# A change to a kernel

A Trainium2 kernel in raw Bass. Each change is traced through the code before it is run; then its result is given, and at the end why.

## The inputs

From the reference program:

~~~python
D_MODEL = 1024
BATCH = 1
SEQ = 256
DEPTH = 2
DEC_BATCH = 8
DEC_SEQ = 1
PAST_LEN = 2048
PAGE_SIZE = 128
N_HEADS = 16
HEAD_DIM = 64
WINDOWS = (128, 512, 2048)
DILATIONS = (1, 4, 16)
N_DGROUPS = 3
BAND = 128
N_BUCKETS = 32
MAX_DISTANCE = 2048
POOL_WINDOWS = (2, 4, 8, 16)
POOL_CH = D_MODEL // 4
POOL_STATE = max(POOL_WINDOWS) - 1
N_EGROUPS = 4
EXPERTS_PER_GROUP = 4
N_EXPERTS = N_EGROUPS * EXPERTS_PER_GROUP
TOP_K = 2
D_EXPERT = D_MODEL // 2
MOE_BLOCK = 1024
N_ATT = (DEPTH + 1) // 2
N_POOL = DEPTH // 2
RMS_EPS = 1e-6
NEG = -1e30
kernel_name = 'hybrid_dilated_pool_hmoe_step'
_drawn_inputs = setup_inputs
def setup_inputs(seed: int = 0) -> dict:
    key = jax.random.key(seed)
    ks = jax.random.split(key, 24)
    def nrm(k, shape, s=1.0):
        return s * jax.random.normal(k, shape, jnp.float32)
    def gain(k, shape):
        return 1.0 + 0.02 * jax.random.normal(k, shape, jnp.float32)
    qkv_cols = N_DGROUPS * 3 * N_HEADS * HEAD_DIM
    hd = N_HEADS * HEAD_DIM
    return {
        'x_prompt': nrm(ks[0], (BATCH, SEQ, D_MODEL)),
        'x_sample': nrm(ks[1], (DEC_BATCH, DEC_SEQ, D_MODEL)),
        'cache_kv_w128': nrm(ks[2], (N_ATT, DEC_BATCH, min(WINDOWS[0], PAST_LEN), 2, N_HEADS, HEAD_DIM)),
        'cache_kv_w512': nrm(ks[3], (N_ATT, DEC_BATCH, min(WINDOWS[1], PAST_LEN), 2, N_HEADS, HEAD_DIM)),
        'cache_kv_w2048': nrm(ks[4], (N_ATT, DEC_BATCH, min(WINDOWS[2], PAST_LEN), 2, N_HEADS, HEAD_DIM)),
        'state_pool': nrm(ks[5], (N_POOL, DEC_BATCH, POOL_STATE, D_MODEL)),
        'w_qkv': nrm(ks[6], (N_ATT, D_MODEL, qkv_cols), D_MODEL ** -0.5),
        'q_norm': gain(ks[7], (N_ATT, N_DGROUPS, HEAD_DIM)),
        'k_norm': gain(ks[8], (N_ATT, N_DGROUPS, HEAD_DIM)),
        'w_o': nrm(ks[9], (N_ATT, hd, D_MODEL), hd ** -0.5),
        'rel_bias': nrm(ks[10], (N_BUCKETS, N_DGROUPS * N_HEADS), 0.1),
        'attn_norm': gain(ks[11], (N_ATT, D_MODEL)),
        'pool_norm': gain(ks[12], (N_POOL, D_MODEL)),
        'pool_w': nrm(ks[13], (N_POOL, len(POOL_WINDOWS), POOL_CH, POOL_CH), POOL_CH ** -0.5),
        'pool_b': nrm(ks[14], (N_POOL, D_MODEL), 0.01),
        'pool_scale': gain(ks[15], (N_POOL, D_MODEL)),
        'ffn_norm': gain(ks[16], (DEPTH, D_MODEL)),
        'router_group_w': nrm(ks[17], (DEPTH, D_MODEL, N_EGROUPS), D_MODEL ** -0.5),
        'router_group_b': nrm(ks[18], (DEPTH, N_EGROUPS), 0.01),
        'router_expert_w': nrm(ks[19], (DEPTH, D_MODEL, N_EXPERTS), D_MODEL ** -0.5),
        'router_expert_b': nrm(ks[20], (DEPTH, N_EXPERTS), 0.01),
        'w_gate': nrm(ks[21], (DEPTH, N_EXPERTS, D_MODEL, D_EXPERT), D_MODEL ** -0.5),
        'w_up': nrm(ks[22], (DEPTH, N_EXPERTS, D_MODEL, D_EXPERT), D_MODEL ** -0.5),
        'w_down': nrm(ks[23], (DEPTH, N_EXPERTS, D_EXPERT, D_MODEL), D_EXPERT ** -0.5),
    }
def setup_inputs(seed=0):
    import zlib
    import numpy as np
    out = dict(_drawn_inputs(seed))
    spreads = {}
    factors = {'q_norm': 3.537,
     'k_norm': 3.595,
     'attn_norm': 2.818,
     'pool_b': 4.857,
     'pool_scale': 11.793,
     'router_expert_b': 19.989,
     'pool_norm': 2.909,
     'ffn_norm': 5.045,
     'router_group_b': 8.0}
    for name, (base, spread) in spreads.items():
        noise = np.random.default_rng([zlib.crc32(name.encode()), seed]).standard_normal(out[name].shape)
        drawn = base * np.exp(spread * noise) if base else spread * noise
        out[name] = __import__('jax').numpy.asarray(drawn.astype(out[name].dtype))
    for name, factor in factors.items():
        out[name] = (out[name] * factor).astype(out[name].dtype)
    return out
~~~

## The kernel

This version passes the check below. Parts that the changes do not touch are left out, as marked.

~~~python
from contextlib import ExitStack
import concourse.bass as bass
from concourse import mybir
# ... lines 4 to 9 stand in the diff
DILATIONS = (1, 4, 16)
WINDOWS = (128, 512, 2048)
POOL_WINDOWS = (2, 4, 8, 16)
NEG = -1e30
RMS_EPS = 1e-6
class Chain:
    def __init__(self, eng, sem):
        self.eng, self.sem, self.base, self.k, self.i, self.per = eng, sem, 0, 0, 0, 0
    def __call__(self, instruction):
        instruction.then_inc(self.sem, 1)
        self.k += 1
        self.eng.wait_ge(self.sem, self.i * self.per + (self.base + self.k))
    def enter(self, i, per, first=0):
        self.base += self.k - first * per
        self.k, self.i, self.per = 0, i, per
    def leave(self, end):
        assert self.k == self.per, (self.k, self.per)
        self.base += end * self.per
        self.k, self.i, self.per = 0, 0, 0
# ... lines 29 to 35 stand in the diff
    T = SEQ + NS
    KT = D // P
    G = len(WINDOWS)
    NB, GH = rel_bias.shape
    H = GH // G
    HD = D // H
    PAIRS = H // 2
    BH = NS * H
    NE = w_gate.shape[1]
    FT = w_gate.shape[3] // P
    NG = router_group_w.shape[2]
    EPG = NE // NG
    NR = NG + NE
    LAYERS = w_gate.shape[0]
    STATE = state_pool.shape[2]
# ... lines 51 to 53 left out
    TPC = CW // P
    NZ = 3 * KT
    NQK = 2 * KT
    CHUNKS = G * NZ // TPC
# ... lines 58 to 63 stand in the diff
    with ExitStack() as ctx:
        def sb(name, shape):
            return ctx.enter_context(nc.sbuf_tensor(name, shape, F32))
        def sem(name):
            return ctx.enter_context(nc.semaphore(name))
        ring_lo = sb("ring_lo", [P, 4 * SLOT])
        hT = sb("hT", [P, KT, T])
        uT = sb("uT", [P, KT, T])
        oT = uT
        region_a = sb("region_a", [P, G * 2 * KT * T + 2 * G * D])
        scratch = sb("scratch", [P, 10752])
        ident = sb("ident", [P, P])
        ones = sb("ones", [P, P])
# ... lines 77 to 83 left out
        tab = sb("tab", [NB + 1, GH])
        tabrep = sb("tabrep", [NB, G, NS, H])
        same_batch = sb("same_batch", [BH, NS])
        rank = sb("rank", [P, NE])
        wr = sb("wr", [P, LAYERS, KT, NR])
# ... lines 89 to 94 stand in the diff
            return region_a[:, (s - 4) * SLOT:(s - 3) * SLOT]
        qk = region_a[:, 0:G * 2 * KT * T].rearrange("p (g w k t) -> p g w k t", g=G, w=2, k=KT)
        v_tok = region_a[:, G * 2 * KT * T:].rearrange("p (b g c) -> p b g c", b=2, g=G)
        def cut(start, shape, region=scratch):
            n = 1
            for s in shape:
                n *= s
            assert start + n <= region.shape[1], (start, n)
            names = "abcd"[:len(shape)]
            v = region[:, start:start + n]
            if len(shape) > 1:
                v = v.rearrange(f"p ({' '.join(names)}) -> p {' '.join(names)}",
                                **{c: s for c, s in zip(names, shape)})
            return v
# ... lines 109 to 127 left out
        v_new = cut(7296, (G, D))
        o_new = cut(10368, (KT, NS, 2))
        q_st = cut(0, (2, G, SEQ))
        k_st = cut(1536, (2, G, SEQ))
        v_st = cut(3072, (2, 2, G * P))
# ... lines 133 to 146 stand in the diff
        pw = cut(A0, (KT, D // 4), region_a)
        inv_count = cut(A0 + 2048, (4, SEQ), region_a)
        state = cut(A0 + 3072, (D,), region_a)
# ... lines 150 to 152 left out
        pool_tok = cut(A0 + 7328, (D,), region_a)
        ybuf = cut(A0 + 8352, (2, T), region_a)
# ... lines 155 to 161 stand in the diff
        bias_copied, bias_stored = sem("bias_copied"), sem("bias_stored")
        x_turned, h_filled = sem("x_turned"), sem("h_filled")
        squares_ready, sums_ready = sem("squares_ready"), sem("sums_ready")
        root_ready, u_ready = sem("root_ready"), sem("u_ready")
        z_ready, zsq_ready, zsum_ready = sem("z_ready"), sem("zsq_ready"), sem("zsum_ready")
        zroot_ready, zn_ready, zn_kept = sem("zroot_ready"), sem("zn_ready"), sem("zn_kept")
        z_turned, z_stored, tokens_sent = sem("z_turned"), sem("z_stored"), sem("tokens_sent")
        q_rep_landed = [sem(f"q_rep_landed{n}") for n in range(3)]
        qk_new_landed, v_new_landed = sem("qk_new_landed"), sem("v_new_landed")
        prod_ready, s_keys_ready, s_turned = sem("prod_ready"), sem("s_keys_ready"), sem("s_turned")
        s_rows_ready, s_exp_ready, p_ready = sem("s_rows_ready"), sem("s_exp_ready"), sem("p_ready")
        p_turned, p_keys_ready = sem("p_turned"), sem("p_keys_ready")
        pv_s_ready, sample_done = sem("pv_s_ready"), sem("sample_done")
        staged = sem("staged")
        bias_landed = [sem(f"bias_landed{n}") for n in range(2)]
        scores_ready, biased, exps_ready = sem("scores_ready"), sem("biased"), sem("exps_ready")
        inv_ready, probs_ready, pt_ready = sem("inv_ready"), sem("probs_ready"), sem("pt_ready")
# ... lines 179 to 189 stand in the diff
        y_turned, y_ready, y_sent = sem("y_turned"), sem("y_ready"), sem("y_sent")
        block = ctx.enter_context(nc.Block())
# ... lines 192 to 197 left out
        RING_WO = RING_KV + 4
# ... lines 199 to 204 left out
        SLOTS = ((2, 3, 4), (5, 0, 1))
        FIRST_USES = (RING_WO + 1, RING_WO + 1, RING_WO, 0, 0, 0)
# ... lines 207 to 211 left out
        def norm_root(act_e, n, h_done, count):
            act_e.wait_ge(h_done, count)
            nc.scalar.activation(sq[:, :, :], hT[:], ACT.Square).then_inc(squares_ready, 1)
            act_e.wait_ge(sums_ready, n + 1)
            nc.scalar.activation(rstd[:, 0, :], bank[7][:, 0:T], ACT.Sqrt, bias=epsc[:, 0:1], scale=1.0 / D).then_inc(root_ready, 1)
        def norm_apply(dve, chain, n, gain):
            dve.wait_ge(root_ready, n + 1)
            chain(nc.vector.reciprocal(rstd[:, 1, :], rstd[:, 0, :]))
            for k in range(KT):
# ... lines 221 to 230 stand in the diff
                for c in range(3):
# ... lines 232 to 237 stand in the diff
                        if w == 0 and half == 0:
                            sp.wait_ge(z_ready, G * NZ)
                        elif (w, half) < (1, 1):
                            sp.wait_ge(prod_ready, ((w * 2 + half - 1) * G + g + 1) * HALF)
# ... lines 242 to 247 stand in the diff
                             w_o[0].rearrange("(s k p) n -> s p k n", p=P, s=2)[s]).then_inc(ring_full[s], 16)
            def expert(e, odd, what):
                s = SLOTS[odd][what]
                src = expert_w[what]
                src = src[e] if isinstance(e, int) else src[ds(e, 1)].rearrange("a p k f -> p (a k) f")
                sp.dma_start(slot(s).rearrange("p (k f) -> p k f", k=FT if what == 2 else KT), src).then_inc(ring_full[s], 16)
            expert(0, 0, 0)
            expert(0, 0, 1)
            sp.wait_ge(bias_stored, 16)
            sp.wait_ge(sample_done, 1)
            def bias_load(h, b):
                sp.dma_start(bias_t[:, b], bass.AP(tensor=bias_dram.tensor, offset=h * (G * BV),
                                                   ap=[[1, P], [BV, G], [1, SEQ]])).then_inc(bias_landed[b], 16)
            for b in range(2):
# ... lines 262 to 283 stand in the diff
                    sp.dma_start(y_prompt[0, b * P:(b + 1) * P, :], y_tok[:, b, :]).then_inc(y_sent, 16)
# ... lines 285 to 305 stand in the diff
                    nc.gpsimd.tensor_copy(qk[:, g, n // KT, n % KT, :], zn[:, n % 4, :]).then_inc(zn_kept, 1)
                pool.wait_ge(z_stored, (g + 1) * NZ)
                dst = kv_p[g][0, 0].rearrange("t w h e -> t w (h e)")
                if g == 0:
                    pool.dma_start(dst[:, 0, :], k_tok[1]).then_inc(tokens_sent, 16)
                    for a in range(2):
                        pool.dma_start(dst[a * HD:(a + 1) * HD, 1, :], v_tok[a * HD:(a + 1) * HD, 1, g, :]).then_inc(tokens_sent, 16)
                else:
                    for b in range(2):
                        pool.dma_start(dst[b * P:(b + 1) * P, 0, :], k_tok[b]).then_inc(tokens_sent, 16)
# ... lines 316 to 344 left out
            with pool.Fori(1, H // 4 - 1) as i:
                for s in range(4):
# ... lines 347 to 358 stand in the diff
            dma(ident[:], c_ident).then_inc(consts_landed, 16)
            dma(bucket_p[0:NB + 1, :, :], c_bucket_prompt).then_inc(consts_landed, 16)
# ... lines 361 to 367 stand in the diff
            for w, v in enumerate((q_norm, k_norm)):
                for g in range(G):
                    for t in range(2):
                        dma(vec_rows[QK_G + 2 * g + w:QK_G + 2 * g + w + 1, t * HD:(t + 1) * HD], v[0, g:g + 1, :]).then_inc(vecs_landed, 16)
            for layer in range(LAYERS):
                dma(wr[:, layer, :, 0:NG], router_group_w[layer].rearrange("(k p) g -> p k g", p=P)).then_inc(consts_landed, 16)
                dma(wr[:, layer, :, NG:], router_expert_w[layer].rearrange("(k p) g -> p k g", p=P)).then_inc(consts_landed, 16)
            dma(brow[:, :, 0:NG], router_group_b.rearrange("(a l) g -> a l g", a=1)).then_inc(consts_landed, 16)
            dma(brow[:, :, NG:], router_expert_b.rearrange("(a l) g -> a l g", a=1)).then_inc(consts_landed, 16)
# ... lines 377 to 381 left out
            with ac.Fori(0, G) as g:
                for s in range(NZ + 4):
# ... lines 384 to 393 left out
                    if s >= 4:
                        n = s - 4
                        what, k = n // KT, n % KT
                        at = slice(k * P, (k + 1) * P)
                        src = bank[4 + n % 2]
# ... lines 399 to 451 left out
            ac.wait_ge(staged, 3 * PAIRS)
            dma(pw, pool_w[0].rearrange("g (k p) f -> p (g k) f", p=P)).then_inc(pool_landed, 16)
            for gi in range(4):
                dma(inv_count[:, gi, :], c_inv_count[gi:gi + 1, :].to_broadcast([P, SEQ])).then_inc(pool_landed, 16)
            dma(state[0:NS * STATE], state_pool[0].rearrange("b s c -> (b s) c")).then_inc(pool_landed, 16)
# ... lines 457 to 479 stand in the diff
            chain = Chain(dve, dve_own)
            vec = nc.vector
            vec.memset(ones[:], 1.0)
# ... lines 483 to 495 left out
            for k in range(KT):
                dve.wait_ge(x_turned, k + 1)
                vec.tensor_copy(hT[:, k, :], bank[k % 4][:, 0:T]).then_inc(h_filled, 1)
            dve.wait_ge(bias_made, 1)
# ... lines 500 to 506 stand in the diff
            with dve.Fori(0, G) as g:
                chain.enter(g, NQK + 1)
                chain(vec.tensor_copy(gains[:], vecs[:, ds(g * 2 + QK_G, 2)]))
# ... lines 510 to 526 left out
            for m in range(NS * G):
# ... lines 528 to 533 left out
                at = (half * HALF + b) * H
                last = vec.tensor_reduce(out=s_keys[:, g, at:at + H], in_=prod[:, m % 2, :].rearrange("p (h e) -> p h e", e=HD),
                                         axis=AX_X, op=ALU.add)
# ... lines 537 to 593 left out
            for m in range(KT):
                dve.wait_ge(wo_ready, m + 1)
                vec.tensor_tensor(hT[:, m, :], bank[m % 2][:, 0:T], hT[:, m, :], ALU.add).then_inc(wo_added, 1)
            def wide(v, n):
                return v.to_broadcast([P, 3, n])
# ... lines 599 to 604 stand in the diff
                chain(vec.tensor_copy(logits[0:NS, 2, :], bank[6][0:NS, 2 * NR:3 * NR]))
                gmax = r[0][:, :, 0:1]
                chain(vec.tensor_reduce(out=gmax, in_=lg, axis=AX_X, op=ALU.max))
# ... lines 608 to 630 left out
                dve.wait_ge(router_exp, 2 * layer + 2)
                chain(vec.tensor_reduce(out=r[11][:, :, 0:1], in_=r[1][:, :, 0:NG], axis=AX_X, op=ALU.add))
                chain(vec.tensor_scalar(r[13][:, :, 0:1], r[12][:, :, 0:1], 1.0, None, ALU.add))
# ... lines 634 to 655 stand in the diff
            norm_apply(dve, chain, 2, POOL_G)
# ... lines 657 to 659 left out
            for gi, win in enumerate(POOL_WINDOWS):
                u2 = uT[:, 2 * gi:2 * gi + 2, 0:SEQ]
                chain(vec.tensor_copy(ext[:, 0, :, PAD:], u2))
                at, sh = 0, 1
                while sh < win:
                    chain(vec.tensor_tensor(ext[:, 1 - at, :, PAD:], ext[:, at, :, PAD:], ext[:, at, :, PAD - sh:PAD + SEQ - sh], ALU.add))
                    at, sh = 1 - at, sh * 2
# ... lines 667 to 679 left out
            for m in range(KT):
# ... lines 681 to 683 left out
                vec.tensor_tensor(hT[:, m, :], hT[:, m, :], ybuf[:, m % 2, :], ALU.add).then_inc(pool_y_added, 1)
# ... lines 685 to 691 left out
                    vec.tensor_copy(y_tok[0:n, b, a * 512:(a + 1) * 512], bank[2 * b + a][0:n, :]).then_inc(y_ready, 1)
# ... lines 693 to 699 stand in the diff
            pe.wait_ge(x_landed, 32)
            for k in range(KT):
# ... lines 702 to 705 left out
                nc.tensor.transpose(bank[k % 4][:, SEQ:T], x_tok[0:NS, 2, k * P:(k + 1) * P], ident[0:NS, 0:NS]).then_inc(x_turned, 1)
# ... lines 707 to 712 left out
            with pe.Fori(0, G) as g:
                for s in range(NZ + 3):
                    if s < NZ:
# ... lines 716 to 721 left out
                        at = s % TPC * P
# ... lines 723 to 731 left out
                    if s >= 3:
# ... lines 733 to 736 left out
                        dst = bank[4 + n % 2]
# ... lines 738 to 743 left out
            for g in range(G):
                at = g * (P + 1)
# ... lines 746 to 759 left out
            for half in range(2):
                for g in range(G):
                    pe.wait_ge(ring_full[g], 16 * (RING_KV + 2 + half + 1))
                for b4 in range(HALF):
                    b = half * HALF + b4
                    for j in range(KT):
                        at = (j * NS + b) * 2
# ... lines 767 to 770 left out
            def step(i, s, live, behind):
                h = i * 4 + s
                if live:
# ... lines 774 to 779 left out
                    for g in range(G):
                        at = g % 2 * SEQ
# ... lines 782 to 818 left out
            def router(layer, n_norm):
                pe.wait_ge(u_ready, n_norm + 1)
                for b in range(3):
                    n = P if b < 2 else NS
                    out = bank[6][0:n, b * NR:(b + 1) * NR]
                    for k in range(KT):
# ... lines 825 to 864 stand in the diff
            norm_sums(pe, 2)
            pe.wait_ge(pool_landed, 16 * 7)
            for k in range(KT):
                last = mm(bank[0][:, k * NS:(k + 1) * NS], state[0:NS * STATE, k * P:(k + 1) * P], state_sum[0:NS * STATE, k // 2, :], start=True, stop=True)
# ... lines 869 to 874 left out
            for m in range(KT):
# ... lines 876 to 879 left out
                for ct in range(2):
                    last = mm(bank[1 + m % 2][:, 0:T], pw[:, 2 * gi + ct, ft * P:(ft + 1) * P], pool_z[:, 2 * gi + ct, :], start=(ct == 0), stop=(ct == 1))
                last.then_inc(pool_y_ready, 1)
# ... lines 883 to 889 stand in the diff
                    last = nc.tensor.transpose(bank[2 * b + k // 4][0:n, k % 4 * P:(k % 4 + 1) * P], hT[:, k, b * P:b * P + n], ident[:])
                    if k % 4 == 3:
                        last.then_inc(y_turned, 1)
def constants():
    import math
    import numpy as np
    n_buckets, max_distance, seq, ns = 32, 2048, 256, 8
# ... lines 897 to 905 left out
    for g, (w, d) in enumerate(zip(WINDOWS, DILATIONS)):
        ok = (dist >= 0) & (dist <= w) & (dist % d == 0)
        bp[bucket(np.maximum(dist, 0))[ok], g, np.nonzero(ok)[0]] = one
        bp[n_buckets, g, ~ok] = one
    bs = np.zeros((3, n_buckets, P + 1), np.float32)
# ... lines 911 to 917 stand in the diff
    for gi, w in enumerate(POOL_WINDOWS):
# ... lines 919 to 925 stand in the diff
_OUTS = [(1, 256, 1024), (8, 1, 1024), (1, 1, 128, 2, 16, 64), (1, 1, 256, 2, 16, 64), (1, 1, 256, 2, 16, 64),
         (1, 1, 15, 1024), (1, 8, 128, 2, 16, 64), (1, 8, 512, 2, 16, 64), (1, 8, 2048, 2, 16, 64), (1, 8, 15, 1024)]
def kernel(**inputs):
# ... lines 929 to 935 left out
    for name, a in given:
        arrays[f"in_{name}_dram"] = a
        args.append(nc.dram_tensor(f"in_{name}_dram", a.shape, _mybir.dt.from_np(a.dtype), kind="ExternalInput").ap())
    for i, shape in enumerate(_OUTS):
        args.append(nc.dram_tensor(f"out_{i}_dram", shape, _mybir.dt.float32, kind="ExternalOutput").ap())
# ... lines 941 to 943 left out
~~~

## The check

Each version is built for the chip and then run in the instruction-level simulator with its race detector on. The run must end, and the outputs must be finite and agree with the reference within bounds. A version can fail by a data race, a semaphore race, a deadlock, NaN or inf, wrong values, a read of memory that it has not written, or a refusal by the build. The simulator fills memory that was never written with NaN and refuses most reads of bytes that still belong to an earlier tile. The race detector takes semaphore waits and drains, with what follows from them, as order. Queue order serves between TensorE's matmuls and transposes, except in the row-tile case below; on another engine it does not order a compute instruction's write after an earlier compute instruction's read, whatever the distance. It also counts as data races, when nothing orders them, two engines on one PSUM bank and 32-partition quadrant, reads included; two matmuls from different row tiles of one tiling mode into one bank and quadrant; and two Pool instructions in which different Q7 cores both read or both write the same 16 partitions, the cores being counted from each operand's start partition. A wait on an engine's compute instruction covers its earlier compute instructions. Most reads of SBUF or PSUM bytes last written under another tensor's name are refused, padding included.

## Change 1, to the kernel above

~~~diff
--- before.py
+++ after.py
@@ -4,6 +4,7 @@
 ALU = mybir.AluOpType
 ACT = mybir.ActivationFunctionType
 F32 = mybir.dt.float32
+I32 = mybir.dt.int32
 AX_X = mybir.AxisListType.X
 ds = bass.ds
 P = 128
@@ -29,7 +30,7 @@
 def build(nc, x_prompt, x_sample, cache_w128, cache_w512, cache_w2048, state_pool, w_qkv, q_norm,
           k_norm, w_o, rel_bias, attn_norm, pool_norm, pool_w, pool_b, pool_scale, ffn_norm,
           router_group_w, router_group_b, router_expert_w, router_expert_b, w_gate, w_up, w_down,
-          c_ident, c_bucket_prompt, c_bucket_sample, c_same_batch, c_rank, c_inv_count, c_state_sum,
+          c_ident, c_bucket_prompt, c_bucket_sample, c_same_batch, c_rank, c_inv_count, c_state_sum, c_tri,
           y_prompt, y_sample, kv128_p, kv512_p, kv2048_p, pool_p, kv128_s, kv512_s, kv2048_s, pool_s):
     _, SEQ, D = x_prompt.shape
     NS = x_sample.shape[0]
@@ -58,6 +59,9 @@
     caches = (cache_w128, cache_w512, cache_w2048)
     kv_p, kv_s = (kv128_p, kv512_p, kv2048_p), (kv128_s, kv512_s, kv2048_s)
     HALF = NS // 2
+    CAP = 64
+    NP = NE // 2
+    MAX_ROUNDS = LAYERS * NP * -(-T // CAP)
     assert SEQ == 2 * P and BH == P and KT * P == D and LAYERS == 2 and NZ // TPC == 6
     qkvs_dram = nc.dram_tensor("qkv_of_samples", [NS, G, 3, D], F32, kind="Internal").ap()
     bias_dram = nc.dram_tensor("bias_by_distance", [H, G, BV], F32, kind="Internal").ap()
@@ -89,6 +93,10 @@
         brow = sb("brow", [1, LAYERS, NR])
         rstd = sb("rstd", [P, 2, T])
         small = sb("small", [P, 64])
+        tri = sb("tri", [P, P])
+        slot_no = sb("slot_no", [P, CAP])
+        rounds_f = sb("rounds_f", [P, LAYERS, NP + 1])
+        rounds_i = ctx.enter_context(nc.sbuf_tensor("rounds_i", [1, LAYERS * (NP + 1)], I32))
         def slot(s):
             if s < 4:
                 return ring_lo[:, s * SLOT:(s + 1) * SLOT]
@@ -133,14 +141,22 @@
         bias_t = cut(4608, (2, G, SEQ))
         probs = cut(6144, (2, 9 * P))
         probsT = cut(8448, (2, 9 * P))
-        silu = cut(0, (2, T))
-        act = cut(2 * T, (2, T))
-        hid = cut(4 * T, (FT, T))
-        gate_bc = cut(8 * T, (T,))
-        gatesT = cut(9 * T, (T,))
-        gate_one = cut(10 * T, (T,))
-        logits = cut(11 * T, (3, NR))
-        rt = cut(11 * T + 64, (16, 3, NE))
+        u_tok = cut(0, (3, D))
+        u_slots = cut(3072, (KT, P))
+        silu = cut(4096, (2, FT * CAP))
+        hid = cut(4608, (2, FT, CAP))
+        y_pair = cut(5120, (D,))
+        pick = cut(6144, (3, P))
+        pick_gate = cut(6528, (3, P))
+        place = cut(6912, (T,))
+        logits = cut(7200, (3, NR))
+        rt = cut(7264, (16, 3, NE))
+        chosen = cut(8032, (3, NE))
+        gates = cut(8080, (3, NE))
+        position = cut(8128, (3, NE))
+        pair_at = cut(8176, (2, 3, 2))
+        pair_max = cut(8192, (NP,))
+        pair_rounds = cut(8200, (NP,))
         y_tok = cut(0, (3, D))
         PAD = POOL_WINDOWS[-1]
         A0 = 2 * SLOT
@@ -155,7 +171,7 @@
         zs_tmp = cut(A0 + 8880, (2, NS), region_a)
         bank = [ctx.enter_context(nc.psum_tensor(f"bank{n}", [P, 512], F32)) for n in range(8)]
         x_landed, consts_landed, vecs_landed = sem("x_landed"), sem("consts_landed"), sem("vecs_landed")
-        cache_copied = sem("cache_copied")
+        cache_copied, state_moved = sem("cache_copied"), sem("state_moved")
         ring_full = [sem(f"ring_full{n}") for n in range(6)]
         dve_own, act_own = sem("dve_own"), sem("act_own")
         setup_done, vecs_turned, bias_made = sem("setup_done"), sem("vecs_turned"), sem("bias_made")
@@ -179,11 +195,15 @@
         pt_copied_dve, pt_copied_act = sem("pt_copied_dve"), sem("pt_copied_act")
         pv_ready, o_copied = sem("pv_ready"), sem("o_copied")
         wo_ready, wo_added = sem("wo_ready"), sem("wo_added")
+        u_turned, u_tok_dve, u_tok_act = sem("u_turned"), sem("u_tok_dve"), sem("u_tok_act")
+        rounds_ready, pick_ready, shifted = sem("rounds_ready"), sem("pick_ready"), sem("shifted")
+        gathered, slots_dve, slots_act = sem("gathered"), sem("slots_dve"), sem("slots_act")
+        place_made, place_ready, y_half, y_copied = sem("place_made"), sem("place_ready"), sem("y_half"), sem("y_copied")
+        spread, spread_added, layer_added = sem("spread"), sem("spread_added"), sem("layer_added")
         logits_made, router_arg, router_exp = sem("logits_made"), sem("router_arg"), sem("router_exp")
-        gates_ready, gates_turned, gate_one_ready = sem("gates_ready"), sem("gates_turned"), sem("gate_one_ready")
-        gate_bc_made, gate_bc_ready = sem("gate_bc_made"), sem("gate_bc_ready")
-        up_ready, silu_ready, act_ready = sem("up_ready"), sem("silu_ready"), sem("act_ready")
-        hid_ready, down_ready, down_added = sem("hid_ready"), sem("down_ready"), sem("down_added")
+        chosen_ready, positions_made = sem("chosen_ready"), sem("positions_made")
+        up_ready = [sem("up_ready_even"), sem("up_ready_odd")]
+        silu_ready, hid_ready = sem("silu_ready"), sem("hid_ready")
         pool_landed, state_summed, pooled = sem("pool_landed"), sem("state_summed"), sem("pooled")
         pool_y_ready, pool_y_added = sem("pool_y_ready"), sem("pool_y_added")
         pool_turned, pool_tok_ready, pool_sent = sem("pool_turned"), sem("pool_tok_ready"), sem("pool_sent")
@@ -221,10 +241,35 @@
                 last = nc.vector.scalar_tensor_tensor(out=uT[:, k, :], in0=hT[:, k, :], scalar=vecs[:, gain + k:gain + k + 1],
                                                       in1=rstd[:, 1, :], op0=ALU.mult, op1=ALU.mult)
             last.then_inc(u_ready, 1)
+        def all_rounds(eng, layer, one_round, pair_start=None, chain=None):
+            eng.wait_ge(rounds_ready, layer + 1)
+            with eng.Fori(0, NP) as p:
+                first, end = (eng.value_load(rounds_i[0:1, ds(p + (layer * (NP + 1) + n), 1)], min_val=n, max_val=MAX_ROUNDS)
+                              for n in range(2))
+                if pair_start is not None:
+                    chain.enter(p, 2)
+                    pair_start(layer, p)
+                with eng.Fori(first, end) as q:
+                    one_round(q, p)
+            if chain is not None:
+                chain.leave(NP)
         @block.sync
         def _(sp):
             sp.dma_start(x_tok[:, 0:2, :], x_prompt[0].rearrange("(b p) c -> p b c", p=P)).then_inc(x_landed, 16)
             sp.dma_start(x_tok[0:NS, 2, :], x_sample[:, 0, :]).then_inc(x_landed, 16)
+            PIECES = (1, 4, 16)
+            moved = []
+            for src, out, n in zip(caches, kv_s, PIECES):
+                m = (src.shape[2] - 1) * 2 * D
+                moved.append([v[0].rearrange("b l w h e -> b (l w h e)")[:, at:at + m].rearrange("b (n x y) -> b n x y", n=n, x=16)
+                              for v, at in ((out, 0), (src, 2 * D))])
+            def move(g, b, n):
+                views = []
+                for v in moved[g]:
+                    v = v[b] if isinstance(b, int) else v[ds(b, 1)].rearrange("a n x y -> (a n) x y")
+                    views.append(v[n] if isinstance(n, int) else v[ds(n, 1)].rearrange("a x y -> (a x) y"))
+                sp.dma_start(views[0], views[1]).then_inc(cache_copied, 16)
+            N_PIECES = NS * sum(PIECES)
             for c in range(3):
                 sp.dma_start(slot(c).rearrange("p (k n) -> p k n", k=KT), qkv_chunks[c]).then_inc(ring_full[c], 16)
             with sp.Fori(1, CHUNKS // 3) as r:
@@ -232,6 +277,8 @@
                     sp.wait_ge(z_ready, r * (3 * TPC) + (c - 2) * TPC)
                     sp.dma_start(slot(c).rearrange("p (k n) -> p k n", k=KT),
                                  qkv_chunks[ds(r * 3 + c, 1)].rearrange("a p k n -> p (a k) n")).then_inc(ring_full[c], 16)
+                    for n in range(3 * c, min(3 * c + 3, 8)):
+                        move(2, r, n)
             for w in range(2):
                 for half in range(2):
                     for g in range(G):
@@ -242,6 +289,8 @@
                         else:
                             sp.wait_ge(pv_s_ready, 1)
                         sp.dma_start(slot(g).rearrange("p (b c) -> p b c", b=HALF), kv_strided[g][half, w]).then_inc(ring_full[g], 16)
+            for b in range(NS):
+                move(0, b, 0)
             sp.wait_ge(pv_s_ready, 2)
             for s in range(2):
                 sp.dma_start(slot(s).rearrange("p (k n) -> p k n", k=KT // 2),
@@ -262,22 +311,42 @@
                 bias_load(b, b)
             with sp.Fori(1, PAIRS) as r:
                 for b in range(2):
+                    move(2, 0, r * 2 + b - 2)
                     sp.wait_ge(biased, r * 2 + b - 1)
                     bias_load(r * 2 + b, b)
+            for n in range(2 * PAIRS - 2, 16):
+                move(2, 0, n)
             sp.wait_ge(staged, 3 * PAIRS)
             expert(0, 0, 2)
             expert(1, 1, 0)
             sp.wait_ge(wo_ready, KT)
             expert(1, 1, 1)
             expert(1, 1, 2)
-            with sp.Fori(1, LAYERS * NE // 2) as r:
+            def next_pair(r, rounds):
                 for odd in range(2):
-                    for what in range(3):
-                        if what < 2:
-                            sp.wait_ge(up_ready, r * (2 * FT) + (odd - 1) * FT)
-                        else:
-                            sp.wait_ge(down_ready, r * (2 * KT) + (odd - 1) * KT)
+                    for what in range(2):
+                        sp.wait_ge(up_ready[odd], rounds)
                         expert(r * 2 + odd, odd, what)
+                for odd in range(2):
+                    sp.wait_ge(y_half, rounds * 2)
+                    expert(r * 2 + odd, odd, 2)
+            def rounds_at(layer, p):
+                return sp.value_load(rounds_i[0:1, ds(p + layer * (NP + 1), 1)], min_val=1, max_val=MAX_ROUNDS)
+            sp.wait_ge(rounds_ready, 1)
+            with sp.Fori(1, NP + 1) as p:
+                next_pair(p, rounds_at(0, p))
+                for n in range(PIECES[1]):
+                    move(1, p - 1, n)
+                for b in (6, 7):
+                    for n in range(2):
+                        move(2, b, p + (8 * n - 1))
+            for b in range(1, 6):
+                move(2, b, 15)
+            sp.wait_ge(rounds_ready, 2)
+            with sp.Fori(1, NP) as p:
+                next_pair(p + NP, rounds_at(1, p))
+                for b in range(1, 6):
+                    move(2, b, p + 7)
             for b in range(3):
                 sp.wait_ge(y_ready, 2 * (b + 1))
                 if b < 2:
@@ -285,21 +354,11 @@
                 else:
                     sp.dma_start(y_sample[:, 0, :], y_tok[0:NS, b, :]).then_inc(y_sent, 16)
             sp.wait_ge(y_sent, 48)
+            sp.wait_ge(cache_copied, 16 * N_PIECES)
         @block.gpsimd
         def _(pool):
-            n_copies = 0
-            for src, dst in zip(caches, kv_s):
-                row = 2 * D
-                m = (src.shape[2] - 1) * row
-                a = src[0].rearrange("b l w h e -> b (l w h e)")
-                o = dst[0].rearrange("b l w h e -> b (l w h e)")
-                for b in range(NS):
-                    pool.dma_start(o[b, 0:m].rearrange("(x y) -> x y", x=16),
-                                   a[b, row:row + m].rearrange("(x y) -> x y", x=16)).then_inc(cache_copied, 16)
-                    n_copies += 1
             pool.dma_start(pool_s[0, :, 0:STATE - 1, :].rearrange("b s c -> b (s c)"),
-                           state_pool[0, :, 1:STATE, :].rearrange("b s c -> b (s c)")).then_inc(cache_copied, 16)
-            n_copies += 1
+                           state_pool[0, :, 1:STATE, :].rearrange("b s c -> b (s c)")).then_inc(state_moved, 16)
             for g in range(G):
                 for n in range(NQK):
                     pool.wait_ge(zn_ready, g * NZ + n + 1)
@@ -347,12 +406,7 @@
                     step(i, s, s % 2 == 0)
             for s in range(4):
                 step(H // 4 - 1, s, s == 0)
-            with pool.Fori(0, LAYERS * NE) as e:
-                pool.wait_ge(gate_bc_ready, e + 1)
-                for j in range(FT):
-                    pool.wait_ge(act_ready, e * FT + (j + 1))
-                    nc.gpsimd.tensor_tensor(hid[:, j, :], act[:, j % 2, :], gate_bc, ALU.mult).then_inc(hid_ready, 1)
-            pool.wait_ge(cache_copied, 16 * n_copies)
+            pool.wait_ge(state_moved, 16)
         @block.scalar
         def _(ac):
             dma = ac.dma_start
@@ -361,7 +415,9 @@
             dma(bucket_s[:], c_bucket_sample.rearrange("g n k -> n g k")).then_inc(consts_landed, 16)
             dma(tab[0:NB, :], rel_bias).then_inc(consts_landed, 16)
             dma(same_batch[:], c_same_batch).then_inc(consts_landed, 16)
-            dma(rank[:], c_rank).then_inc(consts_landed, 16)
+            dma(rank[:], c_rank[:, 0:NE]).then_inc(consts_landed, 16)
+            dma(slot_no[:], c_rank[:, NE:]).then_inc(consts_landed, 16)
+            dma(tri[:], c_tri).then_inc(consts_landed, 16)
             for at, v in ((ATTN_G, attn_norm[0]), (POOL_G, pool_norm[0]), (POOL_B, pool_b[0]), (POOL_S, pool_scale[0])):
                 dma(vec_rows[at:at + KT, :], v.rearrange("(k p) -> k p", p=P)).then_inc(vecs_landed, 16)
             dma(vec_rows[FFN_G[0]:FFN_G[0] + 2 * KT, :], ffn_norm.rearrange("l (k p) -> (l k) p", p=P)).then_inc(vecs_landed, 16)
@@ -457,23 +513,33 @@
             dma(state_sum[0:NS * STATE], c_state_sum).then_inc(pool_landed, 16)
             for layer in range(LAYERS):
                 if layer:
-                    norm_root(ac, 2, down_added, NE * KT)
+                    norm_root(ac, 2, layer_added, 1)
                     ac.wait_ge(pool_tok_ready, 1)
                     dma(pool_p[0, 0], pool_tok[0:STATE]).then_inc(pool_sent, 16)
                     dma(pool_s[0, :, STATE - 1, :], pool_tok[STATE:STATE + NS]).then_inc(pool_sent, 16)
                     norm_root(ac, 3, pool_y_added, KT)
                 else:
                     norm_root(ac, 1, wo_added, KT)
+                for b in range(3):
+                    n = P if b < 2 else NS
+                    ac.wait_ge(u_turned, 6 * layer + 2 * b + 2)
+                    nc.scalar.activation(u_tok[0:n, b, D // 2:], bank[2 * b + 1][0:n, :], ACT.Copy).then_inc(u_tok_act, 1)
                 for which in range(2):
                     ac.wait_ge(router_arg, 2 * layer + which + 1)
                     v = rt[:, 1, :, 0:NG] if which == 0 else rt[:, 12, :, 0:1]
                     nc.scalar.activation(v, v, ACT.Exp).then_inc(router_exp, 1)
-                with ac.Fori(layer * NE, (layer + 1) * NE) as e:
-                    ac.wait_ge(gate_bc_made, e + 1)
-                    nc.scalar.activation(gate_bc, bank[6][:, 0:T], ACT.Copy).then_inc(gate_bc_ready, 1)
-                    for j in range(FT):
-                        ac.wait_ge(up_ready, e * FT + (j + 1))
-                        nc.scalar.activation(silu[:, j % 2, :], bank[j % 2][:, 0:T], ACT.Silu).then_inc(silu_ready, 1)
+                def one_round(q, p):
+                    ac.wait_ge(place_made, q + 1)
+                    nc.scalar.activation(place, bank[6][:, 0:T], ACT.Copy).then_inc(place_ready, 1)
+                    ac.wait_ge(gathered, q * 2 + 2)
+                    nc.scalar.activation(u_slots[:, KT // 2:, :], bank[1].rearrange("p (k n) -> p k n", n=P), ACT.Copy).then_inc(slots_act, 1)
+                    for e in range(2):
+                        ac.wait_ge(up_ready[e], q + 1)
+                        nc.scalar.activation(silu[:, e, :], bank[2 + e][:, 0:FT * CAP], ACT.Silu).then_inc(silu_ready, 1)
+                    for a in range(2):
+                        ac.wait_ge(y_half, q * 2 + (a + 1))
+                        nc.scalar.activation(y_pair[:, a * 512:(a + 1) * 512], bank[4 + a][:, :], ACT.Copy).then_inc(y_copied, 1)
+                all_rounds(ac, layer, one_round)
             ac.wait_ge(pool_sent, 32)
         @block.vector
         def _(dve):
@@ -500,7 +566,7 @@
             for g in range(G):
                 last = vec.tensor_copy(bias_rows[0:H, g, :], bank[4 + g][0:H, 0:BV])
             last.then_inc(bias_copied, 1)
-            dve.wait_ge(consts_landed, 16 * 12)
+            dve.wait_ge(consts_landed, 16 * 14)
             for g in range(G):
                 chain(vec.tensor_copy(tabrep[:, g, :, :], tab[0:NB, g * H:(g + 1) * H].rearrange("p (a h) -> p a h", a=1).to_broadcast([NB, NS, H])))
             norm_apply(dve, chain, 0, ATTN_G)
@@ -599,6 +665,10 @@
             def router(layer):
                 lg, le = logits[:, :, 0:NG], logits[:, :, NG:]
                 r = [rt[:, n] for n in range(16)]
+                for b in range(3):
+                    n = P if b < 2 else NS
+                    dve.wait_ge(u_turned, 6 * layer + 2 * b + 1)
+                    vec.tensor_copy(u_tok[0:n, b, 0:D // 2], bank[2 * b][0:n, :]).then_inc(u_tok_dve, 1)
                 chain(vec.memset(logits[:, 2, :], 0.0))
                 dve.wait_ge(logits_made, layer + 1)
                 vec.tensor_copy(logits[:, 0:2, :], bank[6][:, 0:2 * NR].rearrange("p (t n) -> p t n", t=2))
@@ -634,22 +704,53 @@
                 chain(vec.tensor_tensor(r[13][:, :, 0:1], r[13][:, :, 0:1], r[11][:, :, 0:1], ALU.mult))
                 chain(vec.reciprocal(r[14][:, :, 0:1], r[13][:, :, 0:1]))
                 chain(vec.tensor_tensor(r[15][:, :, 0:1], r[14][:, :, 0:1], r[12][:, :, 0:1], ALU.mult))
+                vec.tensor_tensor(chosen, r[7], r[10], ALU.add).then_inc(chosen_ready, 1)
                 chain(vec.tensor_tensor(r[7], r[7], wide(r[14][:, :, 0:1], NE), ALU.mult))
                 chain(vec.tensor_tensor(r[10], r[10], wide(r[15][:, :, 0:1], NE), ALU.mult))
-                vec.tensor_tensor(r[7], r[7], r[10], ALU.add).then_inc(gates_ready, 1)
-                dve.wait_ge(gates_turned, layer + 1)
-                chain(vec.tensor_copy(gatesT[0:NE], bank[5][0:NE, 0:T]))
+                chain(vec.tensor_tensor(gates, r[7], r[10], ALU.add))
+                dve.wait_ge(positions_made, layer + 1)
+                chain(vec.memset(position[:, 2, :], 0.0))
+                vec.tensor_tensor(position[:, 0:2, :], bank[6][:, 64:64 + 2 * NE].rearrange("p (b e) -> p b e", b=2), chosen[:, 0:2, :], ALU.mult)
+                chain(vec.tensor_tensor(position[0:NS, 2, :], bank[6][0:NS, 64 + 2 * NE:64 + 3 * NE], chosen[0:NS, 2, :], ALU.mult))
+                chain(vec.tensor_scalar(position, position, -1.0, None, ALU.add))
+                chain(vec.tensor_reduce(out=pair_max, in_=bank[6][:, 128:128 + NE].rearrange("p (n a) -> p n a", a=2), axis=AX_X, op=ALU.max))
+                chain(vec.tensor_scalar(pair_rounds, pair_max, float(CAP), 1.0, ALU.is_gt, ALU.add))
+                for full in range(2 * CAP, T, CAP):
+                    chain(vec.scalar_tensor_tensor(out=pair_rounds, in0=pair_max, scalar=float(full), in1=pair_rounds, op0=ALU.is_gt, op1=ALU.add))
+                rf = rounds_f[:, layer, :]
+                chain(vec.tensor_copy(rf[:, 0:1], rounds_f[:, 0, NP:]) if layer else vec.memset(rf[:, 0:1], 0.0))
+                for p in range(NP):
+                    chain(vec.tensor_tensor(rf[:, p + 1:p + 2], rf[:, p:p + 1], pair_rounds[:, p:p + 1], ALU.add))
+                vec.tensor_copy(rounds_i[0:1, layer * (NP + 1):(layer + 1) * (NP + 1)], rounds_f[0:1, layer, :]).then_inc(rounds_ready, 1)
+            def pair_start(layer, p):
+                e = p * 2
+                chain(vec.tensor_copy(pair_at[:, 0], position[:, :, ds(e, 2)]))
+                chain(vec.tensor_copy(pair_at[:, 1], gates[:, :, ds(e, 2)]))
+                vec.memset(small[:, 62:63], 0.0)
+            def one_round(q, p):
+                for b in range(3):
+                    n = P if b < 2 else NS
+                    for e in range(2):
+                        at = slice(e * CAP, (e + 1) * CAP)
+                        vec.tensor_scalar(pick_gate[0:n, b, at], slot_no[0:n, :], pair_at[0:n, 0, b, e:e + 1], pair_at[0:n, 1, b, e:e + 1],
+                                          ALU.is_equal, ALU.mult)
+                        last = vec.tensor_scalar(pick[0:n, b, at], slot_no[0:n, :], pair_at[0:n, 0, b, e:e + 1], None, ALU.is_equal)
+                last.then_inc(pick_ready, 1)
+                dve.wait_ge(pick_ready, q + 1)
+                vec.tensor_scalar(pair_at[:, 0], pair_at[:, 0], -float(CAP), None, ALU.add).then_inc(shifted, 1)
+                dve.wait_ge(shifted, q + 1)
+                dve.wait_ge(gathered, q * 2 + 1)
+                vec.tensor_copy(u_slots[:, 0:KT // 2, :], bank[0].rearrange("p (k n) -> p k n", n=P)).then_inc(slots_dve, 1)
+                for e in range(2):
+                    dve.wait_ge(silu_ready, q * 2 + (e + 1))
+                    vec.tensor_tensor(hid[:, e].rearrange("p f n -> p (f n)"), bank[2 + e][:, FT * CAP:], silu[:, e, :], ALU.mult).then_inc(hid_ready, 1)
+                for m in range(KT):
+                    dve.wait_ge(spread, q * KT + (m + 1))
+                    vec.tensor_tensor(hT[:, m, :], bank[6 + m % 2][:, 0:T], hT[:, m, :], ALU.add).then_inc(spread_added, 1)
             def experts(layer):
-                with dve.Fori(layer * NE, (layer + 1) * NE) as e:
-                    vec.tensor_scalar(gate_one[0:NE], gatesT[0:NE], ident[0:NE, ds(e - layer * NE, 1)], None, ALU.mult).then_inc(gate_one_ready, 1)
-                    for j in range(FT):
-                        dve.wait_ge(silu_ready, e * FT + (j + 1))
-                        if j >= 2:
-                            dve.wait_ge(hid_ready, e * FT + (j - 1))
-                        vec.tensor_tensor(act[:, j % 2, :], bank[2 + j % 2][:, 0:T], silu[:, j % 2, :], ALU.mult).then_inc(act_ready, 1)
-                    for m in range(KT):
-                        dve.wait_ge(down_ready, e * KT + (m + 1))
-                        vec.tensor_tensor(hT[:, m, :], bank[4 + m % 2][:, 0:T], hT[:, m, :], ALU.add).then_inc(down_added, 1)
+                dve.wait_ge(rounds_ready, layer + 1)
+                all_rounds(dve, layer, one_round, pair_start, chain)
+                vec.memset(small[:, 61:62], 0.0).then_inc(layer_added, 1)
             norm_apply(dve, chain, 1, FFN_G[0])
             router(0)
             experts(0)
@@ -693,7 +794,7 @@
         @block.tensor
         def _(pe):
             mm = nc.tensor.matmul
-            pe.wait_ge(consts_landed, 16 * 12)
+            pe.wait_ge(consts_landed, 16 * 14)
             pe.wait_ge(setup_done, 1)
             pe.wait_ge(vecs_landed, 16 * (5 + 4 * G))
             nc.tensor.transpose(bank[7][:, 0:NVEC], vec_rows[:], ident[0:NVEC, 0:NVEC]).then_inc(vecs_turned, 1)
@@ -825,40 +926,68 @@
                         mm(out, uT[:, k, b * P:b * P + n], wr[:, layer, k, :], start=(k == 0), stop=False)
                     last = mm(out, ones[0:1, 0:n], brow[:, layer, :], start=False, stop=True)
                 last.then_inc(logits_made, 1)
-                pe.wait_ge(gates_ready, layer + 1)
                 for b in range(3):
                     n = P if b < 2 else NS
-                    last = nc.tensor.transpose(bank[5][0:NE, b * P:b * P + n], rt[0:n, 7, b, :], ident[0:n, 0:n])
-                last.then_inc(gates_turned, 1)
+                    for k in range(KT):
+                        last = nc.tensor.transpose(bank[2 * b + k // 4][0:n, k % 4 * P:(k % 4 + 1) * P], uT[:, k, b * P:b * P + n], ident[:])
+                        if k % 4 == 3:
+                            last.then_inc(u_turned, 1)
+                pe.wait_ge(chosen_ready, layer + 1)
+                sizes = (P, P, NS)
+                for b in range(3):
+                    out = bank[6][0:sizes[b], 64 + b * NE:64 + (b + 1) * NE]
+                    for a in range(b + 1):
+                        w = tri if a == b else ones
+                        mm(out, w[0:sizes[a], 0:sizes[b]], chosen[0:sizes[a], a, :], start=(a == 0), stop=(a == b))
+                for a in range(3):
+                    last = mm(bank[6][:, 128:128 + NE], ones[0:sizes[a], :], chosen[0:sizes[a], a, :], start=(a == 0), stop=(a == 2))
+                last.then_inc(positions_made, 1)
+                pe.wait_ge(u_tok_dve, 3 * layer + 3)
+                pe.wait_ge(u_tok_act, 3 * layer + 3)
+            weights = [(slot(a).rearrange("p (k f) -> p k f", k=KT), slot(b).rearrange("p (k f) -> p k f", k=KT),
+                        slot(c).rearrange("p (k f) -> p k f", k=FT)) for a, b, c in SLOTS]
+            def one_round(q, p, layer):
+                def weights_there(s):
+                    pe.wait_ge(ring_full[s], p * 16 + 16 * (layer * NP + FIRST_USES[s] + 1))
+                pe.wait_ge(pick_ready, q + 1)
+                sizes = (P, P, NS)
+                for m in range(KT):
+                    for b in range(3):
+                        last = mm(bank[m // 4][:, m % 4 * P:(m % 4 + 1) * P], u_tok[0:sizes[b], b, m * P:(m + 1) * P],
+                                  pick[0:sizes[b], b, :], start=(b == 0), stop=(b == 2))
+                    if m % 4 == 3:
+                        last.then_inc(gathered, 1)
+                for b in range(3):
+                    last = nc.tensor.transpose(bank[6][:, b * P:b * P + sizes[b]], pick_gate[0:sizes[b], b, :], ident[0:sizes[b], 0:sizes[b]])
+                last.then_inc(place_made, 1)
+                pe.wait_ge(slots_dve, q + 1)
+                pe.wait_ge(slots_act, q + 1)
+                for e in range(2):
+                    for w in range(2):
+                        weights_there(SLOTS[e][w])
+                        for j in range(FT):
+                            at = (w * FT + j) * CAP
+                            for k in range(KT):
+                                last = mm(bank[2 + e][:, at:at + CAP], weights[e][w][:, k, j * P:(j + 1) * P],
+                                          u_slots[:, k, e * CAP:(e + 1) * CAP], start=(k == 0), stop=(k == KT - 1))
+                    last.then_inc(up_ready[e], 1)
+                for a in range(2):
+                    for e in range(2):
+                        weights_there(SLOTS[e][2])
+                        pe.wait_ge(hid_ready, q * 2 + (e + 1))
+                        for f in range(FT):
+                            last = mm(bank[4 + a][e * CAP:(e + 1) * CAP, :], hid[:, e, f, :], weights[e][2][:, f, a * 512:(a + 1) * 512],
+                                      start=(f == 0), stop=(f == FT - 1))
+                    last.then_inc(y_half, 1)
+                pe.wait_ge(place_ready, q + 1)
+                for m in range(KT):
+                    if m % 4 == 0:
+                        pe.wait_ge(y_copied, q * 2 + (m // 4 + 1))
+                    if m >= 2:
+                        pe.wait_ge(spread_added, q * KT + (m - 1))
+                    mm(bank[6 + m % 2][:, 0:T], y_pair[:, m * P:(m + 1) * P], place, start=True, stop=True).then_inc(spread, 1)
             def experts(layer):
-                with pe.Fori(layer * NE // 2, (layer + 1) * NE // 2) as r:
-                    for odd in range(2):
-                        e = r * 2 + odd
-                        wg, wu, wd = (slot(s) for s in SLOTS[odd])
-                        wg = wg.rearrange("p (k f) -> p k f", k=KT)
-                        wu = wu.rearrange("p (k f) -> p k f", k=KT)
-                        wd = wd.rearrange("p (k f) -> p k f", k=FT)
-                        for what in range(2):
-                            s = SLOTS[odd][what]
-                            pe.wait_ge(ring_full[s], r * 16 + 16 * (FIRST_USES[s] + 1))
-                        for j in range(FT):
-                            if j >= 2:
-                                pe.wait_ge(act_ready, e * FT + (j - 1))
-                            for w, bk in ((wg, bank[j % 2]), (wu, bank[2 + j % 2])):
-                                for k in range(KT):
-                                    last = mm(bk[:, 0:T], w[:, k, j * P:(j + 1) * P], uT[:, k, :], start=(k == 0), stop=(k == KT - 1))
-                            last.then_inc(up_ready, 1)
-                            if j == 0:
-                                pe.wait_ge(gate_one_ready, e + 1)
-                                mm(bank[6][:, 0:T], ones[0:NE, :], gate_one[0:NE], start=True, stop=True).then_inc(gate_bc_made, 1)
-                        pe.wait_ge(ring_full[SLOTS[odd][2]], r * 16 + 16 * (FIRST_USES[SLOTS[odd][2]] + 1))
-                        pe.wait_ge(hid_ready, e * FT + FT)
-                        for m in range(KT):
-                            if m >= 2:
-                                pe.wait_ge(down_added, e * KT + (m - 1))
-                            for f in range(FT):
-                                last = mm(bank[4 + m % 2][:, 0:T], wd[:, f, m * P:(m + 1) * P], hid[:, f, :], start=(f == 0), stop=(f == FT - 1))
-                            last.then_inc(down_ready, 1)
+                all_rounds(pe, layer, lambda q, p: one_round(q, p, layer))
             norm_sums(pe, 1)
             router(0, 1)
             experts(0)
@@ -883,7 +1012,7 @@
             norm_sums(pe, 3)
             router(1, 3)
             experts(1)
-            pe.wait_ge(down_added, LAYERS * NE * KT)
+            pe.wait_ge(layer_added, LAYERS)
             for b in range(3):
                 n = P if b < 2 else NS
                 for k in range(KT):
@@ -911,7 +1040,7 @@
     for g, d in enumerate(DILATIONS):
         bs[g, bucket((P - np.arange(P + 1)) * d), np.arange(P + 1)] = one
     same = np.repeat(np.eye(ns, dtype=np.float32), P // ns, axis=0)
-    rank = np.tile(16 - np.arange(16, dtype=np.float32), (P, 1))
+    rank = np.tile(np.concatenate([16 - np.arange(16), np.arange(64)]).astype(np.float32), (P, 1))
     inv = np.stack([one / np.minimum(w, np.arange(seq) + 1).astype(np.float32) for w in POOL_WINDOWS]).astype(np.float32)
     n_state = POOL_WINDOWS[-1] - 1
     ssum = np.zeros((ns, n_state, 4, ns), np.float32)
@@ -919,7 +1048,8 @@
         for b in range(ns):
             ssum[b, n_state - (w - 1):, gi, b] = one
     return {"c_ident": np.eye(P, dtype=np.float32), "c_bucket_prompt": bp, "c_bucket_sample": bs, "c_same_batch": same,
-            "c_rank": rank, "c_inv_count": inv, "c_state_sum": ssum.reshape(ns * n_state, 4, ns)}
+            "c_rank": rank, "c_inv_count": inv, "c_state_sum": ssum.reshape(ns * n_state, 4, ns),
+            "c_tri": np.triu(np.ones((P, P), np.float32))}
 _INS = ['x_prompt', 'x_sample', 'cache_kv_w128', 'cache_kv_w512', 'cache_kv_w2048', 'state_pool', 'w_qkv', 'q_norm',
         'k_norm', 'w_o', 'rel_bias', 'attn_norm', 'pool_norm', 'pool_w', 'pool_b', 'pool_scale', 'ffn_norm',
         'router_group_w', 'router_group_b', 'router_expert_w', 'router_expert_b', 'w_gate', 'w_up', 'w_down']
~~~

### Trace

1. Hunks, in order.
 - I32 is added, `c_tri` becomes an input, and CAP=64, NP=8 and MAX_ROUNDS=2·8·5=80 are defined.
 - SBUF gains `tri`, `slot_no`, `rounds_f` and `rounds_i`.
 - The scratch cuts of the expert phase are relaid, from `u_tok` at 0 to `pair_rounds` at 8200.
 - The semaphores are replaced, and `state_moved` is split from `cache_copied`.
 - `all_rounds` is new: a dynamic loop nested in a pair loop.
 - SP takes over the cache copies (`move`) and paces expert loads by `rounds_i`.
 - Pool loses the copies and the `hid` product.
 - ACT and PE wait for 14 constants; ACT gets the token copy and `one_round`.
 - DVE gets `chosen`, `position`, round counts, `pair_start` and `one_round`.
 - PE gets token transposes, count matmuls, gather, down and spread.
 - Constants `c_rank` and `c_tri` change.

2. Cuts: is there overlap?
 - `u_tok` 0–3072, `u_slots` –4096, `silu` 2·256 –4608, `hid` –5120, `y_pair` –6144.
 - `pick` –6528, `pick_gate` –6912, `place` –7176, `logits` 7200–7260.
 - `rt` 7264–8032, `chosen` –8080, `gates` –8128, `position` –8176, `pair_at` –8188, `pair_max` 8192–8200, `pair_rounds` –8208.
 
 These are disjoint and below 10752. Old uses of the same scratch (`bias_t`, `probs`) end before PE's `wo_ready`, for which DVE waits KT times. The place of `sq` is left out.

3. Cache pieces: does each get copied once?
 - Group 0: 8 moves.
 - Group 1: p=1..8 gives b=0..7 with 4 pieces, 32 in all.
 - Group 2, b=0: r=1..7 gives pieces 0..13, then 14 and 15.
 - Group 2, b=1..5: pieces 0..7 in the chunk loop (CHUNKS//3=6, r=1..5), 15 after layer 0, and 8..14 in layer 1.
 - Group 2, b=6,7: p−1 and p+7 for p=1..8, so 0..15.
 
 The total is 8+32+128=168=8·21, and the final wait matches. The rows are 16·16256, 16·16352 and 16·16376 elements, all whole.

4. Weight ring: can SP overwrite a slot in use? At layer 0, p=1, `rounds_at` reads the cumulative count after pair 0. `up_ready[odd]` must reach it before gate and up are replaced, and `y_half` twice it before down is replaced. PE waits `p * 16 + 16 * (layer * NP + FIRST_USES[s] + 1)`. Layer 0's p=8 loads experts 16 and 17, and layer 1 has p=1..7 loading pairs 9..15. That is 16 pairs, and the counts agree.

5. Round counts: 1 plus tests above 64, 128, 192 and 256 gives at most 5 for 264 tokens. `rf[0]` of layer 1 takes `rounds_f[:, 0, NP:]`, so q keeps rising. `rounds_i` is written before `rounds_ready`, which every reader awaits. The layers occupy separate bytes.

6. PE round, PSUM.
 - Gather fills bank 0, which DVE reads at `q * 2 + 1`, and bank 1, which ACT reads at `q * 2 + 2`.
 - Place goes to bank 6, gate and up to banks 2 and 3, each group finished before the next start.
 - Down writes bank 4+a, partitions 0–63 and 64–127. The Trainium skill's PSUM page gives zero regions per bank and quadrant, so the second expert's start leaves the first expert's partitions alone.
 - Spread alternates banks 6 and 7. `place_ready` guards the reuse of bank 6, and `spread_added, q * KT + (m - 1)` the reuse from m=2.
 - The next round begins at `pick_ready`, which follows all of DVE's spread reads.

 No two engines are left on one bank.

7. DVE round, same-engine order. The picks read `pair_at`, and the shift writes it. Does a wait stand between? `dve.wait_ge(pick_ready, q + 1)` does, and `shifted` then guards the next picks. `pair_start` calls chain twice, matching `enter(p, 2)` and `leave(NP)`. The additions to `hT` in consecutive rounds are separated by that same `pick_ready` wait.

8. Router count matmuls: `tri` is upper triangular, so the inclusive count through token m results. Multiplying by `chosen` and subtracting 1 gives −1 for unselected tokens, which never equals slots 0..63. Columns 64–111 and 128–143 of bank 6 do not meet the logits at 0–59. Those logits reads precede `chosen_ready` on DVE.

9. Router, the new line among the chained ones:
 `vec.tensor_tensor(chosen, r[7], r[10], ALU.add).then_inc(chosen_ready, 1)`
 `chain(vec.tensor_tensor(r[7], r[7], wide(r[14][:, :, 0:1], NE), ALU.mult))`
 The first reads rt[7] (7264+7·48=7600..7648) and rt[10]. The second writes 7600..7648 in place. Is there a wait on DVE between them? `Chain.__call__` issues the instruction, increments `dve_own`, and only then waits. The wait of the preceding chain (for r[15]) comes before `chosen` is issued and cannot cover it. `chosen_ready` is awaited only by PE, and DVE never waits on it here. So the read of rt[7] by the `chosen` instruction and the following write of rt[7] have only the Vector queue between them.

10. Could something else close it? The following write depends on r[14], already awaited before `chosen`. PE's answer, `positions_made`, is awaited by DVE only three instructions later. The wait after the r[7] multiply does cover `chosen`, but only for the r[10] write. Under the stated check, queue order on an engine other than TensorE does not order a write after an earlier read. The before version had no such pair: both multiplies were chained, and the unchained sum came after them. The pair is executed unconditionally in `router(0)`.

11. Remaining places. `layer_added` is incremented by a last DVE memset, which covers the `hT` additions before it. `small` columns 61 and 62 may have other users in left-out lines. Constant count: the visible list grows by two, 12 to 14, as both waits do. Pool's final wait of 16 matches its single state copy.

12. Weighing: the indices, counts, ring and banks close. One fault remains, met in the first router on every schedule: the unordered write of rt[7] after the read that forms `chosen`. Values would likely be right, since both run in queue order, but the race detector is expected to report a data race in SBUF on scratch columns 7600–7648.

Verdict before the run: it fails with a data race (chance of passing: 12 in 100).

### Result

The version passed the check.

## Why change 1 passed

A near version failed with a data race:

~~~text
RaceCondition: Single-core race (core 0)
WRITE(scratch) without proper synchronization with prior op READ(scratch) which is DVE instruction #479, but this WRITE is only synchronized with DVE instructions through #477.
Prior Instruction I-2225 : DVE TensorScalarPtr out=[dt.float32@scratch_set+6144:[[10752, 128], [1, 64]]] in=[dt.float32@slot_no_set:[[64, 128], [1, 64]], dt.float32@scratch_set+8176:[[10752, 128], [1, 1]]] op0=AluOpType.is_equal reverse0=False op1=AluOpType.bypass reverse1=False apply_transpose=False is_tensor_scalar_addr=False is_scalar_tensor_tensor=False is_tensor_tensor_scan=False negate_second_output=False 
[cut]
~~~

From that version to this one (the hunks that bear on the fault; 8 others are left out):

~~~diff
--- before.py
+++ after.py
@@ -738,4 +737,5 @@
                         last = vec.tensor_scalar(pick[0:n, b, at], slot_no[0:n, :], pair_at[0:n, 0, b, e:e + 1], None, ALU.is_equal)
                 last.then_inc(pick_ready, 1)
+                dve.wait_ge(pick_ready, q + 1)
                 vec.tensor_scalar(pair_at[:, 0], pair_at[:, 0], -float(CAP), None, ALU.add).then_inc(shifted, 1)
                 dve.wait_ge(shifted, q + 1)
~~~

The easiest place to break was the in-place shift in DVE's `one_round`. Twelve pick instructions read `pair_at` as pointer scalars; then `vec.tensor_scalar(pair_at[:, 0], pair_at[:, 0], -float(CAP), ...)` overwrites it. The rule, from the stated check, is that queue order on an engine other than TensorE does not order a write after an earlier read. `dve.wait_ge(pick_ready, q + 1)` supplies the order: `pick_ready` is raised by the last pick, and a wait covers earlier instructions. `shifted` then guards the next round's picks.

The near version lacked that wait. Its message names a prior read at scratch+8176, the start of `pair_at`, by an `is_equal` writing scratch+6144, the start of `pick`. The later write is cut off, but between that read and the wait on `shifted` the shift is the only printed write to those bytes. Synchronization reached only DVE #477, while the read is #479.

`chosen` followed by the in-place multiply of `r[7]` has no printed wait either, yet was not reported. Likely the multiply's own read of the identical `r[7]` pattern replaces the earlier read in the checker's record, whereas the shift's six-element read does not replace a one-element scalar read. No run isolates this, and it sits badly with the stated rule.

On a chip. No chip run of this version is shown, and a pass in the simulator leaves that open.

The trace in hindsight. The forecast failed at step 12. It treats `vec.tensor_tensor(chosen, r[7], r[10], ALU.add)` before `chain(vec.tensor_tensor(r[7], r[7], ...))` as an expected report. Steps 9 and 10 read the waits correctly: none lies between the two. What was assumed unchecked is that the detector reports every such pair. The printed code did show a difference worth weighing: the multiply reads exactly the `r[7]` pattern that `chosen` read, on the same engine, before writing it. That lowers certainty; it is not a proven exemption.

Step 7 was right: it found the place of the near version's fault and the line that closes it. Step 1 has a slip: the printed waits for 14 constants are DVE's and PE's, while ACT issues the loads. Recounts agree: 168 copies, 16 weight pairs, at most 5 rounds per pair, and `rt[7]` at 7600 to 7648.

To carry over. When a DVE loop adds an in-place update of values that earlier instructions read as pointer scalars, check for a wait on the last reader before the update. A second unordered pair whose writer re-reads the identical pattern deserves a less certain forecast.
